# A change to a kernel

A Trainium2 kernel in Tile for eight cores. Each change is traced through the code before it is run; then its result is given, and at the end why.

## The inputs

From the reference program:

~~~python
D_MODEL = 2048
BATCH = 1
SEQ = 256
DEPTH = 1
HEAD_DIM = 128
N_HEAD_SLOTS = 8
DILATED_GROUPS = ((128, 1), (512, 4), (2048, 16))
N_GROUPS = len(DILATED_GROUPS)
ATTN_WIDTH = N_HEAD_SLOTS * HEAD_DIM
POOL_WINDOWS = (2, 4, 8, 16)
N_POOL_GROUPS = len(POOL_WINDOWS)
POOL_WIDTH = D_MODEL // 2
POOL_GROUP = POOL_WIDTH // N_POOL_GROUPS
N_BRANCHES = 2
SPLIT_SIZES = (N_GROUPS * ATTN_WIDTH,
               N_GROUPS * ATTN_WIDTH,
               N_GROUPS * ATTN_WIDTH,
               ATTN_WIDTH,
               POOL_WIDTH,
               POOL_WIDTH,
               N_BRANCHES * D_MODEL)
IN_WIDTH = sum(SPLIT_SIZES)
DEEPNORM_ALPHA = (2.0 * DEPTH) ** 0.25
DEEPNORM_BETA = (8.0 * DEPTH) ** -0.25
LN_EPS = 1e-5
NEG_INF = -1e30
kernel_name = "hybrid_dilated_attn_pool_gated_deepnorm"
_drawn_inputs = setup_float32
def setup_float32(seed: int = 0) -> dict:
    key = jax.random.key(0)
    ks = jax.random.split(key, 11)
    f32 = jnp.float32
    x = jax.random.normal(ks[0], (BATCH, SEQ, D_MODEL), f32)
    w_in = jax.random.normal(ks[1], (DEPTH, D_MODEL, IN_WIDTH), f32) * D_MODEL ** -0.5
    b_gate = jax.random.normal(ks[2], (DEPTH, N_BRANCHES * D_MODEL), f32) * 0.02
    w_pool = jax.random.normal(ks[3], (DEPTH, N_POOL_GROUPS, POOL_GROUP, POOL_GROUP), f32) * POOL_GROUP ** -0.5
    pool_scale = 1.0 + 0.02 * jax.random.normal(ks[4], (DEPTH, POOL_WIDTH), f32)
    w_proj_attn = jax.random.normal(ks[5], (DEPTH, ATTN_WIDTH, D_MODEL), f32) * ATTN_WIDTH ** -0.5 * DEEPNORM_BETA
    w_proj_pool = jax.random.normal(ks[6], (DEPTH, POOL_WIDTH, D_MODEL), f32) * POOL_WIDTH ** -0.5 * DEEPNORM_BETA
    w_out = jax.random.normal(ks[7], (DEPTH, D_MODEL, D_MODEL), f32) * D_MODEL ** -0.5 * DEEPNORM_BETA
    ln_gamma = 1.0 + 0.02 * jax.random.normal(ks[8], (DEPTH, D_MODEL), f32)
    ln_beta = 0.02 * jax.random.normal(ks[9], (DEPTH, D_MODEL), f32)
    return {"x": x, "w_in": w_in, "b_gate": b_gate, "w_pool": w_pool, "pool_scale": pool_scale,
            "w_proj_attn": w_proj_attn, "w_proj_pool": w_proj_pool, "w_out": w_out,
            "ln_gamma": ln_gamma, "ln_beta": ln_beta}
def setup_float32(seed=0):
    import zlib
    import numpy as np
    out = dict(_drawn_inputs(seed))
    spreads = {}
    factors = {'b_gate': 8.0,
     'pool_scale': 8.0,
     'w_proj_attn': 3.109,
     'ln_gamma': 2.862,
     'ln_beta': 2.783}
    for name, (base, spread) in spreads.items():
        noise = np.random.default_rng([zlib.crc32(name.encode()), seed]).standard_normal(out[name].shape)
        drawn = base * np.exp(spread * noise) if base else spread * noise
        out[name] = __import__('jax').numpy.asarray(drawn.astype(out[name].dtype))
    for name, factor in factors.items():
        out[name] = (out[name] * factor).astype(out[name].dtype)
    return out
def setup_inputs():
    return {k: jnp.asarray(v).astype(jnp.bfloat16) for k, v in setup_float32(0).items()}
~~~

## The kernel

This version passes the check below.

~~~python
import concourse.bass as bass
import concourse.tile as tile
from concourse import mybir
from concourse.libnrt import (
    TRN2_NUM_CORES_PER_NODE as NODE,
    PhysicalAddress,
    get_dma_mask_from_physical,
    logical_to_physical_core_id,
)
F32 = mybir.dt.float32
BF16 = mybir.dt.bfloat16
I32 = mybir.dt.int32
ACTF = mybir.ActivationFunctionType
ALU = mybir.AluOpType
AX = mybir.AxisListType
ET = mybir.EngineType
ALPHA = 2.0 ** 0.25
EPS = 1e-5
SCALE = 128.0 ** -0.5
ALLC = ("core_a", "core_b", "hbm")
def input_shard_spec():
    return {
        "w_pool": (None, ("core_a", "core_b"), None, "hbm"),
        "pool_scale": (None, ALLC),
        "w_proj_attn": (None, None, ALLC),
        "w_proj_pool": (None, None, ALLC),
        "w_out": (None, None, ALLC),
        "ln_gamma": (None, ALLC),
        "ln_beta": (None, ALLC),
    }
def kernel(tc, ins, outs):
    nc = tc.nc
    x, w_in, out = ins["x"], ins["w_in"], outs[0]
    wcol = w_in[0].rearrange("(k p) (n c) -> p k n c", p=128, c=256)
    with (
        tc.sbuf_pool(name="sb", bufs=1) as sb,
        tc.sbuf_pool(name="wp", bufs=4) as wp,
        tc.psum_pool(name="ps", bufs=1) as ps,
        tc.manual_schedule(engines={ET.PE, ET.SP, ET.Activation, ET.Pool, ET.DVE}),
    ):
        def S(shape, dt, name):
            return sb.tile(shape, dt, name=name)
        def P(shape, dt, tag, name):
            return ps.tile(shape, dt, name=name, tag=tag)
        mm = nc.tensor.matmul
        x_sb = [S([128, 2, 256], BF16, f"x{i}") for i in range(2)]
        xT = [S([128, 2, 256], BF16, f"xT{i}") for i in range(2)]
        xq = S([128, 128], BF16, "xq")
        xTq = S([128, 128], BF16, "xTq")
        every_q = S([128, 8, 128], BF16, "every_q")
        xo = S([128, 256], BF16, "xo")
        xTo = S([128, 256], BF16, "xTo")
        xTh = S([128, 256], BF16, "xTh")
        every_x = S([128, 8, 2, 128], BF16, "every_x")
        xres = S([128, 2, 256], BF16, "xres")
        wpool = S([128, 2, 128], BF16, "wpool")
        gam = S([128, 256], BF16, "gam")
        bet = S([128, 256], BF16, "bet")
        prm = S([128, 5], BF16, "prm")
        cmf = S([128, 2, 4, 256], BF16, "cmf")
        va = S([128, 2, 2, 128], BF16, "va")
        vb = S([128, 2, 128], BF16, "vb")
        uo = S([128, 4, 128], BF16, "uo")
        every_ya = S([128, 8, 256], BF16, "every_ya")
        every_yp = S([128, 8, 256], BF16, "every_yp")
        every_m = [[S([128, 8, 128], BF16, f"every_m{j}{t}") for t in range(2)] for j in range(2)]
        every_st = [S([128, 8, 6], F32, f"every_st{t}") for t in range(2)]
        every_o = [[S([128, 2, 256], BF16, f"every_o{t}{d}") for d in range(4)] for t in range(2)]
        shared = [every_q, every_x, cmf, va, vb, uo, every_ya, every_yp, *every_m[0], *every_m[1], *every_st, *every_o[0], *every_o[1]]
        ident = S([128, 128], BF16, "ident")
        ones = S([128, 512], BF16, "ones")
        nc.gpsimd.memset(ones[:], 1.0)
        nc.gpsimd.affine_select(ident[:], ones[:, 0:128], [[-1, 128]], ALU.is_equal, 0.0, base=0, channel_multiplier=1)
        def ld_x(eng, i):
            eng.dma_start(out=x_sb[i][:], in_=x[0, :, i * 256:(i + 1) * 256].rearrange("(t p) c -> p t c", p=128))
        def arms(engines):
            for arm in tc.SwitchCoreId(engines, n=4 * NODE):
                phys = [logical_to_physical_core_id(lg, arm.node_id_4 & 1, trn_type="TRN2") for lg in range(NODE)]
                lg = phys.index(arm.pa.phys)
                yield arm, phys, lg, lg % 8
        wdma = nc.sync.dma_start
        w0 = [wp.tile([128, 4, 2, 256] if i == 2 else [128, 2, 4, 256], BF16, name=("cm0", "cm1", "tm0", "cm2")[i], tag="w") for i in range(4)]
        ld_x(nc.sync, 0)
        for arm, phys, lg, rank in arms([ET.SP]):
            p_, h_ = divmod(rank, 2)
            c0, cz = h_ * 12 + p_, h_ * 8 + 36 + p_
            def static_cm(i, w):
                for kk in range(2):
                    wdma(out=w[:, kk, 0:3, :], in_=wcol[:, 2 * i + kk, c0:c0 + 9:4, :])
                wdma(out=w[:, :, 3, :], in_=wcol[:, 2 * i:2 * i + 2, cz, :])
            w = w0[0]
            wdma(out=w[:, 0, 0:3, :], in_=wcol[:, 0, c0:c0 + 9:4, :])
            wdma(out=w[:, :, 3, :], in_=wcol[:, 0:2, cz, :])
            ld_x(nc.sync, 1)
            wdma(out=xq[:], in_=x[0, h_ * 128:h_ * 128 + 128, 512 + p_ * 128:640 + p_ * 128])
            wdma(out=w[:, 1, 0:3, :], in_=wcol[:, 1, c0:c0 + 9:4, :])
            static_cm(1, w0[1])
            wdma(out=xo[:], in_=x[0, h_ * 128:h_ * 128 + 128, 1024 + p_ * 256:1280 + p_ * 256])
            t0_, dt_ = h_ * 8 + 24 + p_, h_ * 4 + 4
            for kk in range(4):
                wdma(out=w0[2][:, kk], in_=wcol[:, kk, t0_:t0_ + dt_ + 1:dt_, :])
            static_cm(2, w0[3])
        pid = nc.sync.partition_id()
        pair = pid // 2
        hb = pid % 2
        wt = dict(zip((("cm", 0), ("cm", 1), ("tm", 0), ("cm", 2)), w0))
        def ld_cm(i):
            w = wt["cm", i] = wp.tile([128, 2, 4, 256], BF16, name=f"cm{i}", tag="w")
            for kk in range(2):
                wdma(out=w[:, kk, 0:3, :], in_=wcol[:, 2 * i + kk, bass.ds(hb * 12 + pair, 3, step=4), :])
                if kk == 0:
                    wdma(out=w[:, :, 3, :], in_=wcol[:, 2 * i:2 * i + 2, bass.ds(hb * 8 + 36 + pair, 1), :].rearrange("p k n c -> p k (n c)"))
        def ld_tm(i):
            w = wt["tm", i] = wp.tile([128, 4, 2, 256], BF16, name=f"tm{i}", tag="w")
            wdma(out=w[:, :, 0, :], in_=wcol[:, 4 * i:4 * i + 4, bass.ds(hb * 8 + 24 + pair, 1), :].rearrange("p k n c -> p k (n c)"))
            wdma(out=w[:, :, 1, :], in_=wcol[:, 4 * i:4 * i + 4, bass.ds(hb * 12 + 28 + pair, 1), :].rearrange("p k n c -> p k (n c)"))
        def ld_g(i):
            w = wt["g", i] = wp.tile([128, 4, 2, 256], BF16, name=f"g{i}", tag="w")
            return [
                wdma(out=w[:, :, b, :], in_=wcol[:, 4 * i:4 * i + 4, bass.ds(pid + 48 + 8 * b, 1), :].rearrange("p k n c -> p k (n c)"))
                for b in range(2)]
        def ld_p(i):
            w = wt["p", i] = S([128, 8, 256], BF16, "p1") if i == 1 else wp.tile([128, 8, 256], BF16, name=f"p{i}", tag="w")
            src = (ins["w_proj_attn"][0], ins["w_proj_pool"][0], ins["w_out"][0, 0:1024], ins["w_out"][0, 1024:2048])[i]
            v = src.rearrange("(r p) d -> p r d", p=128)
            return [wdma(out=w[:, 4 * h:4 * h + 4, :], in_=v[:, 4 * h:4 * h + 4, :]) for h in range(2)]
        def ld_small(i):
            if i == 0:
                wdma(out=wpool[:], in_=ins["w_pool"][0, 0].rearrange("(a p) d -> p a d", p=128))
                for b in range(2):
                    wdma(out=prm[:, 2 * b:2 * b + 2],
                         in_=ins["b_gate"][0, b * 2048:(b + 1) * 2048].rearrange("(h j c) -> c h j", h=8, c=128)[:, bass.ds(pid, 1), :].rearrange("c h j -> c (h j)"))
                wdma(out=prm[:, 4:5], in_=ins["pool_scale"][0].rearrange("(c a) -> c a", a=1))
            elif i == 1:
                wdma(out=xres[:], in_=x[0].rearrange("(t p) (h c) -> p t h c", p=128, h=8)[:, :, bass.ds(pid, 1), :].rearrange("p t h c -> p t (h c)"))
            else:
                return [wdma(out=gam[:], in_=ins["ln_gamma"][0].partition_broadcast(128)),
                        wdma(out=bet[:], in_=ins["ln_beta"][0].partition_broadcast(128))]
        loads = [(ld_cm, i) for i in range(3, 8)] + [(ld_tm, i) for i in range(1, 4)] + [
            (ld_g, 0), (ld_g, 1), (ld_small, 0), (ld_g, 2), (ld_g, 3), (ld_p, 0), (ld_p, 1), (ld_p, 2), (ld_small, 1), (ld_p, 3)]
        def after(dmas, insts):
            for d in dmas:
                for i in insts:
                    tc.add_manual_dep(d.ins, i.ins.name, mybir.DependencyInfo(mybir.DependencyClass.Sync, mybir.DependencyReason.DATA),
                                      reason="keep the DMA queues free for an exchange")
        def load_next():
            nxt = loads.pop(0)
            dmas = nxt[0](*nxt[1:])
            if loads and loads[0][0] is ld_small:
                load_next()
            return dmas
        vpid = nc.vector.partition_id()
        Di = S([128, 256], I32, "Di")
        nc.gpsimd.iota(Di[:], [[-1, 256]], base=128, channel_multiplier=1)
        obi = S([128, 256], I32, "obi")
        nc.gpsimd.iota(obi[:], [[1, 256]], base=1, channel_multiplier=0)
        Bi = [S([128, 256], I32, f"Bi{b}") for b in range(2)]
        for b in range(2):
            nc.gpsimd.iota(Bi[b][:], [[1, 256]], base=-128 * b, channel_multiplier=-1)
        epst = S([128, 1], F32, "epst")
        nc.gpsimd.memset(epst[:], 4 * EPS)
        w4 = S([128, 4], F32, "w4")
        for g, w in enumerate((2, 4, 8, 16)):
            nc.gpsimd.memset(w4[:, g:g + 1], float(w))
        Df = S([128, 256], F32, "Df")
        mask = S([128, 3, 256], F32, "mask")
        ge = S([128, 256], F32, "ge")
        tmpi = S([128, 256], I32, "tmpi")
        tmpf = S([128, 256], F32, "tmpf")
        wv = S([128, 1], F32, "wv")
        rc = S([128, 256], F32, "rc")
        band = [S([128, 256], BF16, f"band{b}") for b in range(2)]
        Bf = S([128, 256], F32, "Bf")
        b1 = S([128, 256], F32, "b1")
        def const_a():
            nc.vector.tensor_copy(Df[:], Di[:])
            nc.vector.tensor_scalar(ge[:], Df[:], 0.0, None, ALU.is_ge)
            nc.vector.tensor_scalar(tmpf[:], Df[:], 128.0, None, ALU.is_le)
            nc.vector.tensor_tensor(mask[:, 0, :], ge[:], tmpf[:], ALU.mult)
        def const_b(g):
            nc.vector.tensor_scalar(tmpi[:], Di[:], (0, 3, 15)[g], None, ALU.bitwise_and)
            nc.vector.tensor_copy(tmpf[:], tmpi[:])
            nc.vector.scalar_tensor_tensor(mask[:, g, :], tmpf[:], 0.0, ge[:], ALU.is_equal, ALU.mult)
        def const_c():
            nc.vector.tensor_scalar(mask[:], mask[:], 1e30, -1e30, ALU.mult, ALU.add)
            nc.vector.tensor_copy(wv[:], w4[:, bass.ds(vpid // 2, 1)])
            nc.vector.tensor_copy(rc[:], obi[:])
            nc.vector.tensor_scalar(rc[:], rc[:], wv[:], None, ALU.min)
            nc.vector.reciprocal(rc[:], rc[:])
        def const_d(b):
            nc.vector.tensor_copy(Bf[:], Bi[b][:])
            nc.vector.tensor_scalar(b1[:], Bf[:], wv[:], None, ALU.is_lt)
            nc.vector.scalar_tensor_tensor(b1[:], Bf[:], 0.0, b1[:], ALU.is_ge, ALU.mult)
            nc.vector.tensor_tensor(b1[:], b1[:], rc[:], ALU.mult)
            nc.vector.scalar_tensor_tensor(band[b][:], Bf[:], 0.0, b1[:], ALU.is_equal, ALU.subtract)
        consts = [const_a, lambda: const_b(1), lambda: const_b(2), const_c, lambda: const_d(0), lambda: const_d(1)]
        with tc.collective(replica_groups=[list(range(8))], shared_outs=[t[:] for t in shared], sems=9) as cc:
            def bcast(dst, src, k, pat="R p f -> S p R f"):
                inc = cc.remote_dma_broadcast_einops(dst, src, remote_sem=cc.sems[k], repeat=pat)
                cc.wait_inc(cc.sems[k], inc, acquire=[dst])
            def pair_exchange(k, plan, acquire):
                for arm in tc.SwitchCoreId([ET.Pool], n=4 * NODE):
                    phys = [logical_to_physical_core_id(lg, arm.node_id_4 & 1, trn_type="TRN2") for lg in range(NODE)]
                    lg = phys.index(arm.pa.phys)
                    moves = plan(lg % 2)
                    trs, used = [], 0
                    for to_mate, n, src, dst in moves:
                        pd = phys[lg ^ 1] if to_mate else phys[lg]
                        engines = ((1 << n) - 1) << used
                        used += n
                        assert get_dma_mask_from_physical(arm.pa.phys, pd) & engines == engines
                        pa = PhysicalAddress.from_phys(pd)
                        trs.append(bass.RemoteDMATransfer(
                            dma_engine_mask=engines, srcs=[src],
                            dsts=[bass.Dst(dst, rid=pa.rid, pnc=pa.pnc, write_sem=cc.sems[k].sem)],
                            alu_op=bass.HOSTGEN_ALU_COPY))
                    cc.remote_dma_fused(trs)
                cc.wait_inc(cc.sems[k], 16, acquire=acquire)
            pcm = [P([128, 2, 256], F32, f"b{s}", f"pcm{s}") for s in range(4)]
            po2 = [P([128, 256], F32, f"b{6 + t}", f"pout{t}") for t in range(2)]
            def xpose(i):
                if i == 0:
                    for kk in range(2):
                        px = P([128, 256], BF16, f"b{4 + kk}", f"px0{kk}")
                        for t in range(2):
                            nc.tensor.transpose(px[:, t * 128:(t + 1) * 128], x_sb[0][:, t, kk * 128:(kk + 1) * 128], ident[:])
                        if kk == 0:
                            nc.vector.tensor_copy(xT[0][:, 0, 0:128], px[:, 0:128])
                            nc.scalar.copy(xT[0][:, 0, 128:256], px[:, 128:256])
                        else:
                            nc.vector.tensor_copy(xT[0][:, kk, :], px[:])
                    return
                px = P([128, 2, 256], BF16, "b5", f"px{i}")
                for kk in range(2):
                    for t in range(2):
                        nc.tensor.transpose(px[:, kk, t * 128:(t + 1) * 128], x_sb[i][:, t, kk * 128:(kk + 1) * 128], ident[:])
                nc.vector.tensor_copy(xT[i][:], px[:])
            def xTk(k):
                if k < 4:
                    return xT[k // 2][:, k % 2, :]
                if k < 8:
                    return every_q[:, 2 * (k - 4):2 * (k - 4) + 2, :].rearrange("p a b -> p (a b)")
                p, kk = divmod(k - 8, 2)
                return every_x[:, 2 * p:2 * p + 2, kk, :]
            def xTt(k, t):
                return every_x[:, k // 2 * 2 - 8 + t, k % 2, :] if k >= 8 else xTk(k)[:, t * 128:(t + 1) * 128]
            def qshare():
                pxq = P([128, 128], BF16, "b4", "pxq")
                nc.tensor.transpose(pxq[:], xq[:], ident[:])
                nc.scalar.copy(xTq[:], pxq[:])
                bcast(every_q[:], xTq[:], 0)
            def xshare():
                pxo = P([128, 256], BF16, "b4", "pxo")
                for kk in range(2):
                    nc.tensor.transpose(pxo[:, kk * 128:(kk + 1) * 128], xo[:, kk * 128:(kk + 1) * 128], ident[:])
                nc.vector.tensor_copy(xTh[:], pxo[:])
            def xsend(mm_op):
                after([nc.vector.tensor_copy(xTo[:], xTh[:])], [mm_op])
                bcast(every_x[:].rearrange("p r k t -> p r (k t)"), xTo[:], 1)
            def run_consts(n):
                for _ in range(min(n, len(consts))):
                    consts.pop(0)()
            def warm(t, stop):
                mm(po2[t][:], ones[:, 0:128], ones[:, 0:256], start=True, stop=stop)
            for i in range(8):
                warm(i % 2, i < 7)
            nc.scalar.preload_act_table(ACTF.Exp)
            xpose(0)
            warm(0, False)
            ptm = [P([128, 2, 2, 128], F32, f"b{4 + t}", f"ptm{t}") for t in range(2)]
            def tm_mm(i, ks=range(4)):
                for kk in ks:
                    k = 4 * i + kk
                    for t in range(2):
                        op = mm(ptm[t][:].rearrange("p a b c -> p (a b c)"), xTt(k, t),
                           wt["tm", i][:, kk].rearrange("p a b -> p (a b)"), start=(k == 0), stop=(k == 15))
                return op
            for i in range(8):
                for kk in range(2):
                    if i == 0 and kk == 1:
                        qshare()
                        xpose(1)
                    if i == 1 and kk == 1:
                        xshare()
                    if i == 0 and kk == 0:
                        for t in range(2):
                            for s in range(4):
                                for h in range(2):
                                    mm(pcm[s][:, h, t * 128:(t + 1) * 128], w0[0][:, 0, s, h * 128:(h + 1) * 128], xT[0][:, 0, t * 128:(t + 1) * 128],
                                       start=(t == 0 and h == 0), stop=False)
                        continue
                    for s in range(4):
                        for h in range(2):
                            mm(pcm[s][:, h, :], wt["cm", i][:, kk, s, h * 128:(h + 1) * 128], xTk(2 * i + kk),
                               start=False, stop=(i == 7 and kk == 1 and h == 1))
                run_consts(1)
                if i < 7:
                    load_next()
                if i == 1:
                    xsend(tm_mm(0))
                    load_next()
            cms = S([128, 2, 4, 256], BF16, "cms")
            after(load_next(), [(nc.vector.tensor_copy if s % 2 == 0 else nc.scalar.copy)(cms[:, :, s, :], pcm[s][:]) for s in range(4)])
            pair_exchange(2, lambda h: [
                (True, 8, cms[:, 1 - h].rearrange("p a b -> p (a b)"), cmf[:, h].rearrange("p a b -> p (a b)")),
                (False, 8, cms[:, h].rearrange("p a b -> p (a b)"), cmf[:, h].rearrange("p a b -> p (a b)")),
            ], [cmf[:]])
            tm_mm(1)
            load_next()
            tm_mm(2, range(0, 2))
            s0 = P([128, 3, 128], F32, "b2", "s0")
            for g in range(3):
                mm(s0[:, g, :], cmf[:, 0, g, 0:128], cmf[:, 1, g, 0:128], start=(g == 0), stop=(g == 2))
            s1a = P([128, 2, 256], F32, "b3", "s1a")
            s1b = P([128, 256], F32, "b1", "s1b")
            for g in range(3):
                mm(s1a[:, g, :] if g < 2 else s1b[:], cmf[:, 0, g, 128:256], cmf[:, 1, g, :], start=(g != 1), stop=(g != 0))
            tm_mm(2, range(2, 4))
            load_next()
            tm_mm(3)
            sm1 = S([128, 3, 256], F32, "sm1")
            sm0 = S([128, 3, 128], F32, "sm0")
            mx = S([128, 2], F32, "mx")
            e0 = S([128, 3, 128], BF16, "e0")
            e1 = S([128, 3, 256], BF16, "e1")
            den = S([128, 2], F32, "den")
            rden = S([128, 2], F32, "rden")
            nc.vector.scalar_tensor_tensor(sm0[:], s0[:], SCALE, mask[:, :, 128:256], ALU.mult, ALU.add)
            nc.vector.tensor_reduce(mx[:, 0:1], sm0[:], AX.XY, ALU.max, negate=True)
            nc.scalar.activation(e0[:], sm0[:], ACTF.Exp, bias=mx[:, 0:1], accum_out=den[:, 0:1])
            nc.vector.scalar_tensor_tensor(sm1[:, 0:2, :], s1a[:], SCALE, mask[:, 0:2, :], ALU.mult, ALU.add)
            nc.vector.scalar_tensor_tensor(sm1[:, 2, :], s1b[:], SCALE, mask[:, 2, :], ALU.mult, ALU.add)
            nc.vector.tensor_reduce(mx[:, 1:2], sm1[:], AX.XY, ALU.max, negate=True)
            nc.scalar.activation(e1[:], sm1[:], ACTF.Exp, bias=mx[:, 1:2], accum_out=den[:, 1:2])
            nc.vector.reciprocal(rden[:, 0:1], den[:, 0:1])
            nc.vector.tensor_scalar(e0[:], e0[:], rden[:, 0:1], None, ALU.mult)
            tms = [S([128, 2, 2, 128], BF16, f"tms{i}") for i in range(2)]
            tms_copies = [(nc.vector.tensor_copy if t == 0 else nc.scalar.copy)(tms[i][:, :, t, :], ptm[t][:, i]) for i in range(2) for t in range(2)]
            after(load_next()[1:], tms_copies[2:])
            def flat(ap):
                return ap.rearrange("p a b -> p (a b)")
            def plan_tm(h):
                moves = []
                for m in (True, False):
                    moves.append((m, 3 if h else 4, flat(tms[0][:, 1 - h if m else h]), flat(va[:, h])))
                    if h == 0:
                        moves.append((m, 4, flat(tms[1][:, 1 - h if m else h]), flat(vb[:])))
                    else:
                        moves.append((m, 5, tms[1][:].rearrange("p h t c -> p (h t c)"), flat(uo[:])))
                return moves
            pair_exchange(3, plan_tm, [va[:], vb[:], uo[:]])
            nc.vector.reciprocal(rden[:, 1:2], den[:, 1:2])
            nc.vector.tensor_scalar(e1[:], e1[:], rden[:, 1:2], None, ALU.mult)
            tz = S([128, 2, 256], F32, "tz")
            nc.scalar.activation(tz[:], cmf[:, :, 3, :], ACTF.Tanh, scale=0.5)
            sz = S([128, 2, 256], F32, "sz")
            nc.vector.scalar_tensor_tensor(sz[:], tz[:], 1.0, cmf[:, :, 3, :], ALU.add, ALU.mult)
            pg = [P([128, 2, 256], F32, f"b{j}", f"pg{j}") for j in range(2)]
            last_load = []
            def gate_mm(ks):
                for k in ks:
                    if k in (4, 10, 12):
                        last_load[:] = load_next()
                    for j in range(2):
                        for b in range(2):
                            mm(pg[j][:, b, :], wt["g", k // 4][:, k % 4, b, j * 128:(j + 1) * 128], xTk(k),
                               start=(k == 0 and b == 0), stop=(k == 15 and b == 1))
            gate_mm(range(0, 4))
            pt0 = P([128, 3, 256], BF16, "b2", "pt0")
            pt1 = P([128, 3, 128], BF16, "b3", "pt1")
            for g in range(3):
                nc.tensor.transpose(pt0[:, g, 0:128], e0[:, g, :], ident[:])
            for g in range(3):
                nc.tensor.transpose(pt0[:, g, 128:256], e1[:, g, 0:128], ident[:])
                nc.tensor.transpose(pt1[:, g, :], e1[:, g, 128:256], ident[:])
            at0 = S([128, 3, 256], BF16, "at0")
            at1 = S([128, 3, 128], BF16, "at1")
            nc.vector.tensor_copy(at0[:], pt0[:])
            nc.scalar.copy(at1[:], pt1[:])
            hprm = S([128, 5], F32, "hprm")
            nc.vector.tensor_scalar(hprm[:], prm[:], 0.5, None, ALU.mult)
            gate_mm(range(4, 6))
            pp = P([128, 2, 256], F32, "b4", "pp")
            for a in range(2):
                mm(pp[:, a, 0:128], uo[:, 2 * a, :], band[0][:, 0:128], start=(a == 0), stop=False)
                mm(pp[:, a, 128:256], uo[:, 2 * a + 1, :], band[1][:, 128:256], start=False, stop=False)
                mm(pp[:, a, 128:144], uo[:, 2 * a, :], band[0][:, 128:144], start=False, stop=(a == 1))
            pk = S([128, 2, 256], BF16, "pk")
            nc.scalar.mul(pk[:], pp[:], -1.0)
            po = P([128, 256], F32, "b5", "po")
            vs = (va[:, 0], vb[:], va[:, 1])
            for g in range(3):
                mm(po[:], vs[g][:, 0, :], at0[:, g, :], start=(g == 0), stop=False)
            for g in range(3):
                mm(po[:, 128:256], vs[g][:, 1, :], at1[:, g, :], start=False, stop=(g == 2))
            ya = S([128, 256], BF16, "ya")
            nc.vector.scalar_tensor_tensor(ya[:], po[:], 0.5, sz[:, 0, :], ALU.mult, ALU.mult)
            gate_mm(range(6, 8))
            py = P([128, 256], F32, "b2", "py")
            for a in range(2):
                mm(py[:], wpool[:, a, :], pk[:, a, :], start=(a == 0), stop=(a == 1))
            yp = S([128, 256], BF16, "yp")
            yp_op = nc.vector.scalar_tensor_tensor(yp[:], py[:], hprm[:, 4:5], sz[:, 1, :], ALU.mult, ALU.mult)
            bcast(every_ya[:], ya[:], 4)
            bcast(every_yp[:], yp[:], 5)
            after(load_next()[1:], [yp_op])
            gate_mm(range(8, 12))
            gate_mm(range(12, 16))
            assert not loads
            tg = [S([128, 2, 256], F32, f"tg{j}") for j in range(2)]
            for j in range(2):
                for b in range(2):
                    nc.scalar.activation(tg[j][:, b, :], pg[j][:, b, :], ACTF.Tanh, bias=hprm[:, 2 * b + j:2 * b + j + 1], scale=0.5)
            nc.scalar.preload_act_table(ACTF.Sqrt)
            pa = [[P([128, 128], F32, (("b5", "b4"), ("b0", "b5"))[t][j], f"pa{j}{t}") for t in range(2)] for j in range(2)]
            pb = [[P([128, 128], F32, (("b3", "b2"), ("b1", "b3"))[t][j], f"pb{j}{t}") for t in range(2)] for j in range(2)]
            ma = [[S([128, 128], F32, f"ma{j}{t}") for t in range(2)] for j in range(2)]
            mb = [[S([128, 128], F32, f"mb{j}{t}") for t in range(2)] for j in range(2)]
            mg = [[S([128, 128], BF16, f"mg{j}{t}") for t in range(2)] for j in range(2)]
            for t in range(2):
                nc.scalar.mul(po2[t][:], xres[:, t, :], 2 * ALPHA)
            for t in range(2):
                tk = slice(t * 128, (t + 1) * 128)
                for j in range(2):
                    for r in range(8):
                        mm(pa[j][t][:], wt["p", 0][:, r, j * 128:(j + 1) * 128], every_ya[:, r, tk], start=(r == 0), stop=(r == 7))
                    nc.vector.scalar_tensor_tensor(ma[j][t][:], tg[j][:, 0, tk], 1.0, pa[j][t][:], ALU.add, ALU.mult)
                    for r in range(8):
                        mm(pb[j][t][:], wt["p", 1][:, r, j * 128:(j + 1) * 128], every_yp[:, r, tk], start=(r == 0), stop=(r == 7))
                    nc.vector.scalar_tensor_tensor(mb[j][t][:], tg[j][:, 1, tk], 1.0, pb[j][t][:], ALU.add, ALU.mult)
                    mg_op = nc.vector.tensor_tensor(mg[j][t][:], mb[j][t][:], ma[j][t][:], ALU.add)
                    if t == j == 0:
                        after(last_load[1:], [mg_op])
                    bcast(every_m[j][t][:], mg[j][t][:], (0, 1, 6, 7)[2 * t + j])
            after(ld_small(2), [mg_op])
            y = [S([128, 256], F32, f"y{t}") for t in range(2)]
            st6 = [S([128, 6], F32, f"st6{t}") for t in range(2)]
            mv = [S([128, 2], F32, f"mv{t}") for t in range(2)]
            rs = [S([128, 1], F32, f"rs{t}") for t in range(2)]
            yb = [S([128, 256], BF16, f"yb{t}") for t in range(2)]
            for t in range(2):
                for j in range(2):
                    for r in range(8):
                        row = 2 * r + j
                        mm(po2[t][:], every_m[j][t][:, r, :], wt["p", 2 + row // 8][:, row % 8, :],
                           start=False, stop=(j == 1 and r == 7))
            def stats(t):
                nc.vector.bn_stats(st6[t][:], po2[t][:])
                bcast(every_st[t][:], st6[t][:], 4 + 4 * t)
            def aggr(t):
                nc.vector.bn_aggr(mv[t][:], every_st[t][:].rearrange("p a b -> p (a b)"))
                nc.scalar.activation(rs[t][:], mv[t][:, 1:2], ACTF.Sqrt, bias=epst[:])
            def center(t):
                nc.vector.scalar_tensor_tensor(y[t][:], po2[t][:], mv[t][:, 0:1], gam[:], ALU.subtract, ALU.mult)
            def recip(t):
                nc.vector.reciprocal(rs[t][:], rs[t][:])
            def finish(t, cols=slice(0, 256)):
                nc.vector.scalar_tensor_tensor(yb[t][:, cols], y[t][:, cols], rs[t][:], bet[:, cols], ALU.mult, ALU.add)
            for arm, phys, lg, rank in arms([ET.Pool, ET.DVE, ET.Activation]):
                pd = phys[lg - rank]
                d, r = divmod(rank, 2)
                pa_ = PhysicalAddress.from_phys(pd)
                def send(t, cols=slice(0, 256)):
                    cc.remote_dma_fused([bass.RemoteDMATransfer(
                        dma_engine_mask=get_dma_mask_from_physical(arm.pa.phys, pd), srcs=[yb[t][:, cols]],
                        dsts=[bass.Dst(every_o[t][d][:, r, cols], rid=pa_.rid, pnc=pa_.pnc, write_sem=cc.sems[4 * t + d].sem)],
                        alu_op=bass.HOSTGEN_ALU_COPY)])
                stats(0)
                aggr(0)
                center(0)
                recip(0)
                stats(1)
                finish(0)
                send(0)
                aggr(1)
                center(1)
                recip(1)
                for cols in (slice(0, 128), slice(128, 256)):
                    finish(1, cols)
                    send(1, cols)
                if rank == 0:
                    for t in range(2):
                        for dd in range(4):
                            total = sum(bin(get_dma_mask_from_physical(phys[lg + 2 * dd + i], pd)).count("1") for i in range(2))
                            cc.wait_inc(cc.sems[4 * t + dd], total * (1 + t), acquire=[every_o[t][dd][:]])
            for arm in tc.SwitchCoreId([ET.SP, ET.Activation], n=4 * NODE):
                phys = [logical_to_physical_core_id(lg, arm.node_id_4 & 1, trn_type="TRN2") for lg in range(NODE)]
                if phys.index(arm.pa.phys) % 8 == 0:
                    for t in range(2):
                        for d in ((0, 1, 2, 3), (0, 2, 1, 3))[t]:
                            (nc.sync if t == 1 or d % 2 == 0 else nc.scalar).dma_start(
                                out=out[0, t * 128:(t + 1) * 128, d * 512:(d + 1) * 512],
                                in_=every_o[t][d][:].rearrange("p a b -> p (a b)"))
~~~

## The check

Each version is built for the chip and then run in the instruction-level simulator with its race detector on. The run must end, and the outputs must be finite and agree with the reference within bounds. A version can fail by a data race, a semaphore race, a deadlock, NaN or inf, wrong values, a read of memory that it has not written, or a refusal by the build. The simulator fills memory that was never written with NaN and refuses most reads of bytes that still belong to an earlier tile. Tile gives a tile its slot at its first write; tiles of one tag take their slots in the order in which the code first writes them, while other ready work may be reordered; a deadlock over slots is found when the kernel is built. The race detector takes semaphore waits and drains, with what follows from them, as order. Queue order serves between TensorE's matmuls and transposes, except in the row-tile case below; on another engine it does not order a compute instruction's write after an earlier compute instruction's read, whatever the distance. It also counts as data races, when nothing orders them, two engines on one PSUM bank and 32-partition quadrant, reads included; two matmuls from different row tiles of one tiling mode into one bank and quadrant; and two Pool instructions in which different Q7 cores both read or both write the same 16 partitions, the cores being counted from each operand's start partition. A wait on an engine's compute instruction covers its earlier compute instructions. Most reads of SBUF or PSUM bytes last written under another tensor's name are refused, padding included.

## Change 1, to the kernel above

~~~diff
--- before.py
+++ after.py
@@ -43,11 +43,11 @@
         def P(shape, dt, tag, name):
             return ps.tile(shape, dt, name=name, tag=tag)
         mm = nc.tensor.matmul
-        x_sb = [S([128, 2, 256], BF16, f"x{i}") for i in range(2)]
-        xT = [S([128, 2, 256], BF16, f"xT{i}") for i in range(2)]
-        xq = S([128, 128], BF16, "xq")
-        xTq = S([128, 128], BF16, "xTq")
-        every_q = S([128, 8, 128], BF16, "every_q")
+        x0 = S([128, 2, 256], BF16, "x0")
+        xT0 = S([128, 2, 256], BF16, "xT0")
+        xq = S([64, 384], BF16, "xq")
+        xTq = S([128, 192], BF16, "xTq")
+        every_q = S([128, 8, 3, 64], BF16, "every_q")
         xo = S([128, 256], BF16, "xo")
         xTo = S([128, 256], BF16, "xTo")
         xTh = S([128, 256], BF16, "xTh")
@@ -71,8 +71,6 @@
         ones = S([128, 512], BF16, "ones")
         nc.gpsimd.memset(ones[:], 1.0)
         nc.gpsimd.affine_select(ident[:], ones[:, 0:128], [[-1, 128]], ALU.is_equal, 0.0, base=0, channel_multiplier=1)
-        def ld_x(eng, i):
-            eng.dma_start(out=x_sb[i][:], in_=x[0, :, i * 256:(i + 1) * 256].rearrange("(t p) c -> p t c", p=128))
         def arms(engines):
             for arm in tc.SwitchCoreId(engines, n=4 * NODE):
                 phys = [logical_to_physical_core_id(lg, arm.node_id_4 & 1, trn_type="TRN2") for lg in range(NODE)]
@@ -80,7 +78,7 @@
                 yield arm, phys, lg, lg % 8
         wdma = nc.sync.dma_start
         w0 = [wp.tile([128, 4, 2, 256] if i == 2 else [128, 2, 4, 256], BF16, name=("cm0", "cm1", "tm0", "cm2")[i], tag="w") for i in range(4)]
-        ld_x(nc.sync, 0)
+        wdma(out=x0[:], in_=x[0, :, 0:256].rearrange("(t p) c -> p t c", p=128))
         for arm, phys, lg, rank in arms([ET.SP]):
             p_, h_ = divmod(rank, 2)
             c0, cz = h_ * 12 + p_, h_ * 8 + 36 + p_
@@ -90,15 +88,18 @@
                 wdma(out=w[:, :, 3, :], in_=wcol[:, 2 * i:2 * i + 2, cz, :])
             w = w0[0]
             wdma(out=w[:, 0, 0:3, :], in_=wcol[:, 0, c0:c0 + 9:4, :])
+            g_, i_ = divmod(rank, 4)
+            wdma(out=xq[:], in_=x[0, i_ * 64:i_ * 64 + 64, 256 + g_ * 384:640 + g_ * 384])
+            wdma(out=xo[:], in_=x[0, h_ * 128:h_ * 128 + 128, 1024 + p_ * 256:1280 + p_ * 256])
             wdma(out=w[:, :, 3, :], in_=wcol[:, 0:2, cz, :])
-            ld_x(nc.sync, 1)
-            wdma(out=xq[:], in_=x[0, h_ * 128:h_ * 128 + 128, 512 + p_ * 128:640 + p_ * 128])
             wdma(out=w[:, 1, 0:3, :], in_=wcol[:, 1, c0:c0 + 9:4, :])
+            t0_, dt_ = h_ * 8 + 24 + p_, h_ * 4 + 4
+            def static_tm(ks):
+                for kk in ks:
+                    wdma(out=w0[2][:, kk], in_=wcol[:, kk, t0_:t0_ + dt_ + 1:dt_, :])
+            static_tm(range(0, 2))
             static_cm(1, w0[1])
-            wdma(out=xo[:], in_=x[0, h_ * 128:h_ * 128 + 128, 1024 + p_ * 256:1280 + p_ * 256])
-            t0_, dt_ = h_ * 8 + 24 + p_, h_ * 4 + 4
-            for kk in range(4):
-                wdma(out=w0[2][:, kk], in_=wcol[:, kk, t0_:t0_ + dt_ + 1:dt_, :])
+            static_tm(range(2, 4))
             static_cm(2, w0[3])
         pid = nc.sync.partition_id()
         pair = pid // 2
@@ -218,39 +219,36 @@
                 cc.wait_inc(cc.sems[k], 16, acquire=acquire)
             pcm = [P([128, 2, 256], F32, f"b{s}", f"pcm{s}") for s in range(4)]
             po2 = [P([128, 256], F32, f"b{6 + t}", f"pout{t}") for t in range(2)]
-            def xpose(i):
-                if i == 0:
-                    for kk in range(2):
-                        px = P([128, 256], BF16, f"b{4 + kk}", f"px0{kk}")
-                        for t in range(2):
-                            nc.tensor.transpose(px[:, t * 128:(t + 1) * 128], x_sb[0][:, t, kk * 128:(kk + 1) * 128], ident[:])
-                        if kk == 0:
-                            nc.vector.tensor_copy(xT[0][:, 0, 0:128], px[:, 0:128])
-                            nc.scalar.copy(xT[0][:, 0, 128:256], px[:, 128:256])
-                        else:
-                            nc.vector.tensor_copy(xT[0][:, kk, :], px[:])
-                    return
-                px = P([128, 2, 256], BF16, "b5", f"px{i}")
+            def xpose():
                 for kk in range(2):
+                    px = P([128, 256], BF16, f"b{4 + kk}", f"px0{kk}")
                     for t in range(2):
-                        nc.tensor.transpose(px[:, kk, t * 128:(t + 1) * 128], x_sb[i][:, t, kk * 128:(kk + 1) * 128], ident[:])
-                nc.vector.tensor_copy(xT[i][:], px[:])
+                        nc.tensor.transpose(px[:, t * 128:(t + 1) * 128], x0[:, t, kk * 128:(kk + 1) * 128], ident[:])
+                    if kk == 0:
+                        nc.vector.tensor_copy(xT0[:, 0, 0:128], px[:, 0:128])
+                        nc.scalar.copy(xT0[:, 0, 128:256], px[:, 128:256])
+                    else:
+                        nc.vector.tensor_copy(xT0[:, kk, :], px[:])
             def xTk(k):
-                if k < 4:
-                    return xT[k // 2][:, k % 2, :]
+                if k < 2:
+                    return xT0[:, k, :]
                 if k < 8:
-                    return every_q[:, 2 * (k - 4):2 * (k - 4) + 2, :].rearrange("p a b -> p (a b)")
+                    g, b = divmod(k - 2, 3)
+                    return every_q[:, 4 * g:4 * g + 4, b, :]
                 p, kk = divmod(k - 8, 2)
                 return every_x[:, 2 * p:2 * p + 2, kk, :]
             def xTt(k, t):
-                return every_x[:, k // 2 * 2 - 8 + t, k % 2, :] if k >= 8 else xTk(k)[:, t * 128:(t + 1) * 128]
+                if k < 2:
+                    return xT0[:, k, t * 128:(t + 1) * 128]
+                return xTk(k)[:, 2 * t:2 * t + 2, :] if k < 8 else xTk(k)[:, t, :]
             def qshare():
-                pxq = P([128, 128], BF16, "b4", "pxq")
-                nc.tensor.transpose(pxq[:], xq[:], ident[:])
+                pxq = P([128, 192], BF16, "b4", "pxq")
+                for b in range(3):
+                    nc.tensor.transpose(pxq[:, b * 64:(b + 1) * 64], xq[:, b * 128:(b + 1) * 128], ident[0:64, 0:64])
                 nc.scalar.copy(xTq[:], pxq[:])
-                bcast(every_q[:], xTq[:], 0)
+                bcast(every_q[:].rearrange("p r k t -> p r (k t)"), xTq[:], 0)
             def xshare():
-                pxo = P([128, 256], BF16, "b4", "pxo")
+                pxo = P([128, 256], BF16, "b5", "pxo")
                 for kk in range(2):
                     nc.tensor.transpose(pxo[:, kk * 128:(kk + 1) * 128], xo[:, kk * 128:(kk + 1) * 128], ident[:])
                 nc.vector.tensor_copy(xTh[:], pxo[:])
@@ -265,7 +263,7 @@
             for i in range(8):
                 warm(i % 2, i < 7)
             nc.scalar.preload_act_table(ACTF.Exp)
-            xpose(0)
+            xpose()
             warm(0, False)
             ptm = [P([128, 2, 2, 128], F32, f"b{4 + t}", f"ptm{t}") for t in range(2)]
             def tm_mm(i, ks=range(4)):
@@ -278,15 +276,14 @@
             for i in range(8):
                 for kk in range(2):
                     if i == 0 and kk == 1:
-                        qshare()
-                        xpose(1)
-                    if i == 1 and kk == 1:
                         xshare()
                     if i == 0 and kk == 0:
                         for t in range(2):
+                            if t:
+                                qshare()
                             for s in range(4):
                                 for h in range(2):
-                                    mm(pcm[s][:, h, t * 128:(t + 1) * 128], w0[0][:, 0, s, h * 128:(h + 1) * 128], xT[0][:, 0, t * 128:(t + 1) * 128],
+                                    mm(pcm[s][:, h, t * 128:(t + 1) * 128], w0[0][:, 0, s, h * 128:(h + 1) * 128], xT0[:, 0, t * 128:(t + 1) * 128],
                                        start=(t == 0 and h == 0), stop=False)
                         continue
                     for s in range(4):
@@ -296,8 +293,10 @@
                 run_consts(1)
                 if i < 7:
                     load_next()
+                if i == 0:
+                    tm_mm(0, range(0, 2))
                 if i == 1:
-                    xsend(tm_mm(0))
+                    xsend(tm_mm(0, range(2, 4)))
                     load_next()
             cms = S([128, 2, 4, 256], BF16, "cms")
             after(load_next(), [(nc.vector.tensor_copy if s % 2 == 0 else nc.scalar.copy)(cms[:, :, s, :], pcm[s][:]) for s in range(4)])
~~~

### Trace

1. Hunks in order.
- Tiles: `x_sb`/`xT` pairs become `x0`, `xT0`. `xq` becomes [64,384], `xTq` [128,192], `every_q` [128,8,3,64].
- `ld_x` goes, and `x0` is loaded directly.
- SP arms: the x columns 256:512 load goes. `xq` takes 64 tokens by 384 columns, `xo` moves earlier, and the first half of `tm0` moves ahead of `cm1` (pool tag "w").
- `xpose` handles chunk 0 only, in b4/b5. `xTk`, `xTt` and `qshare` are re-indexed. `pxo` moves from b4 to b5.
- Main loop: `qshare` sits between the t=0 and t=1 matmuls, `xshare` at i=0, kk=1, and `tm_mm(0)` is split over i=0 and i=1. Semaphore indices do not change.

2. Do the new indices name the right columns? `g_, i_ = divmod(rank, 4)`. Rank 0 reads tokens 0:64, columns 256:640. Rank 3 reads tokens 192:256, the same columns. Rank 4 reads tokens 0:64, columns 640:1024, and rank 7 tokens 192:256, columns 640:1024. All are inside 256 by 2048.
On the reading side `g, b = divmod(k - 2, 3)`. k=2 gives (0,0), columns 256:384. k=4 gives (0,2), columns 512:640. k=5 gives (1,0), columns 640:768. k=7 gives (1,2), columns 896:1024. Each is 128k. Slots 4g..4g+3 hold the four token blocks in order, so `every_q[:, 4 * g:4 * g + 4, b, :]` is 256 tokens in order. The values agree with `wcol`'s k.

3. The transposes: `xq[:, b * 128:(b + 1) * 128]` is [64,128], and the identity is `ident[0:64, 0:64]`. The output is [128,64], written to `pxq[:, b * 64:(b + 1) * 64]`, both bf16. The 64x64 corner of the identity is itself an identity. The PSUM page of the Trainium skill says a 2-byte transpose writes pairs as 4-byte words. Here counts are 64 and starts are 0, 128 and 256 bytes, so every pair is an aligned word.
Do these contract on another row tile? All three start at partition 0 and share one row position, and their columns are disjoint. The neighbours in b4 are `px00` before and `ptm0` after, each separated by a copy on another engine that Tile makes TensorE wait for. No row-tile pair meets in one bank.

4. The exchange: `every_q[:].rearrange("p r k t -> p r (k t)")` is [128,8,192], and `xTq[:]` is [128,192]. This fits "R p f -> S p R f" with R=8, the same form as `every_x`'s. Flat column b*64+t in `xTq` lands at [r, b, t], which matches step 2. All 192 columns of `xTq` come from `nc.scalar.copy(xTq[:], pxq[:])`, and all of `pxq` from b=0,1,2. `acquire=[dst]` covers the whole tile before readers. The `inc` comes from the broadcast itself, so no constant goes stale. Semaphore 0 is next used by `every_m[0][0]`, much later, as before.

5. PSUM tags by first write. b4: `px00` (xpose), `pxq` (i=0, between t=0 and t=1), `ptm0` (end of i=0). b5: `px01`, `pxo` (i=0, kk=1), `ptm1`. Is a transpose left that would clear an open `ptm` group's bits? `xshare` now precedes `tm_mm(0, range(0, 2))`, and the i=1 call is deleted. Between k=1 and k=2 only pcm matmuls in b0–b3 run. `start=(k == 0)` clears both full banks and each matmul writes 512 columns, so accumulation to k=15 is whole. In b0–b3, `start=(t == 0 and h == 0)` is not altered by the transposes in b4.

6. Slots of tag "w". The first writes are now `cm0`, `tm0`, `cm1`, `cm2`; before, `cm1` preceded `tm0`. Trips: i=0 loads cm3, freed by cm0 after kk=1. At i=1 `load_next()` loads cm4 ahead of `xsend(tm_mm(0, range(2, 4)))`. Could cm4 wait for tm0's slot in a cycle? If cm4 takes the next slot in allocation order, SP waits for the k=2,3 tm matmuls. Those need `w0[2][:, 2:4]`, queued on SP before cm2 and hence before cm3, and `every_q`, which comes through Pool. Neither needs cm4. If instead it takes cm1's slot, it waits only for i=1. Then cm5 takes the other, and cm6 takes cm2's after i=2. Both orders drain.

7. Other engine cycles. TensorE's t=0 matmuls need `x0` and all four cm0 blocks; `xq` and `xo` are queued among these on SP with nothing to wait for. `qshare` needs `px00` read by the DVE and ACT copies, which depend only on `xpose`. `xshare` needs `px01` read by DVE. `tm_mm(0, range(0, 2))` needs the xTq copy on ACT, the xTh copy on DVE, and tm0's rows 0 and 1. At i=1, `every_q` needs every core's `qshare`, which stands before any wait on `every_q` on each core. No cycle forms.

8. Operand shapes. The moving operand [128,4,64] against `pcm[s][:, h, :]`, [128,256], is the form `every_x[:, 2 * p:2 * p + 2, kk, :]` already has. The new case is the stationary operand: `xTk(k)[:, 2 * t:2 * t + 2, :]` gives [128,2,64] with step 192, 128 columns in all. t=0 takes token blocks 0 and 1, t=1 blocks 2 and 3, so values are right. The SBUF page describes an operand as one start and several step/count pairs, with partitions from dim 0, so hardware can express it. Whether the builder's matmul demands a two-dimensional stationary operand is not printed; the other stationary operands are two-dimensional. This remains the open point.
For k<2, `xT0[:, k, t * 128:(t + 1) * 128]` is [128,128]. For k>=8, `xTk(k)[:, t, :]` equals the former `every_x[:, 2p + t, kk, :]`.

9. Initialisation and leftovers. `xT0[:, 0]` is written in halves by DVE and ACT, and `xT0[:, 1]` by DVE. `xo` is loaded before `xshare`, and `xTh` is written there before `xsend`. No line still names `x_sb`, `xT[`, or `ld_x`. Space per partition: minus 2048 for the second pair; plus 512, 128 and 1024. The total shrinks.

10. Weighing: no race, cycle, unwritten read or wrong column was found. The riskiest access is the [128,2,64] stationary slice of `every_q`; its contents are closed by `bcast(every_q[:].rearrange("p r k t -> p r (k t)"), xTq[:], 0)`, with refusal by the build as the residual risk. The forecast is a pass.

Verdict before the run: it passes the check (chance of passing: 85 in 100).

### Result

The version was refused by the build.

~~~text
AssertionError: matmul: the stationary operand (lhsT) lowers to [[1536, 128], [192, 2], [1, 64]], which must be a [K, M] pattern with exactly one free dimension (got 3 dims including the partition dim); slice or rearrange lhsT so its free dims merge (the compiler back end: "RHS AP can only have one free dimension")
~~~

## Trying a fix

Step 8 left this point open. The message's [192, 2] and [1, 64] are the slot step and token run of `xTk(k)[:, 2 * t:2 * t + 2, :]`; 1536 is the row of `every_q`. Stationary columns need one free dimension, so a packed copy must supply them.

~~~diff
--- before.py
+++ after.py
@@ -49,4 +49,5 @@
         xTq = S([128, 192], BF16, "xTq")
         every_q = S([128, 8, 3, 64], BF16, "every_q")
+        xTs = S([128, 6, 4, 64], BF16, "xTs")
         xo = S([128, 256], BF16, "xo")
         xTo = S([128, 256], BF16, "xTo")
@@ -241,5 +242,7 @@
                 if k < 2:
                     return xT0[:, k, t * 128:(t + 1) * 128]
-                return xTk(k)[:, 2 * t:2 * t + 2, :] if k < 8 else xTk(k)[:, t, :]
+                if k < 8:
+                    return xTs[:, k - 2, 2 * t:2 * t + 2, :].rearrange("p a b -> p (a b)")
+                return xTk(k)[:, t, :]
             def qshare():
                 pxq = P([128, 192], BF16, "b4", "pxq")
@@ -297,4 +300,6 @@
                     tm_mm(0, range(0, 2))
                 if i == 1:
+                    for k in range(2, 8):
+                        nc.vector.tensor_copy(xTs[:, k - 2], xTk(k))
                     xsend(tm_mm(0, range(2, 4)))
                     load_next()
~~~

In `xTs` the two 64-token blocks are adjacent, so the stationary slice merges to 128 columns. Six DVE copies wait for `every_q`, whose path through ACT and Pool needs nothing later on DVE; they precede both `tm_mm(0, range(2, 4))` and the `xTo` copy. The tile adds 3072 bytes per partition, which should fit. The remaining risk is a second fault that the build refusal hid, in the 64-row transposes or the slot order. Chance of passing: 85 in 100.

The patched version passed the check.

The run confirms that packed 128-column slices of `xTs` are accepted and give right values; the patched version was not run on a chip. The patch cures the fault and keeps the change's exchange. It costs 3072 bytes per partition and puts six DVE copies before the tm matmuls for k=2 to 7. "a packed copy must supply them" is too strong: placing the token blocks of `every_q` side by side could also merge the columns.

## Why change 1 failed

Outside the DoubleRow modes, which no matmul here uses, the stationary operand of `matmul` must lower to a [K, M] pattern with exactly one free dimension; the build's message states this rule.

Before change 1, `every_q` was [128, 8, 128], and `xTk(k)[:, t * 128:(t + 1) * 128]` was one contiguous run. In the new layout the two neighbouring token blocks of one k come from two senders, and other column blocks lie between them.

On a chip. The build refuses this version, so no program exists and nothing reaches a chip.

The trace in hindsight. Step 8 reached the operand, but left its legality open, and step 10 called it a residual risk beside a chance of passing of 85 in 100. Step 8 took the SBUF page's several step/count pairs for an operand as showing that the hardware could express this one. That general layout does not settle what the matmul's stationary side accepts. Its comparison with `every_x[:, 2 * p:2 * p + 2, kk, :]` was sound: it was made for the moving operand alone, and the step marked the stationary slice as the new case.

The printed code gave the hint: every stationary operand there has one free dimension, and `xTt` formerly took a single slot for k >= 8 and a contiguous run for k < 8, while `xTk` handed multi-dimensional slices only to the moving side. The passing run of the patched version bears out the column order of step 2 and the exchange of step 4, which it kept. It showed no second fault behind the refusal.

To carry over. When a re-layout changes a slice used as a matmul's stationary operand, write out its step/count pairs and check that the free dimensions merge into one: here the slot step of 192 had to equal the run of 64. A moving operand with the same shape is no evidence.
